# Two-layer encoder: Fourier mixing, bidirectional state-space mixing, gated feed-forward networks

A Trainium2 kernel in Tile, and a series of changes to it. Each change is traced through the code, then its result is given.

The kernel keeps the residual `hT` in SBUF and runs four stages: Fourier mixing, a feed-forward network, a bidirectional state-space layer in eight head groups, and a second feed-forward network with the final norm. `weights` loads fp32 blocks on the sync queue and splits each into a rounded F32R part `wh` and a remainder `wl`; `mm3` then adds three matmul products in PSUM. `const`, `wpool` and `npool` stay open throughout, while each stage opens its own pools and closes them at its end. In the state-space stage `later` and `slot_done` decide the order in which the code issues the pieces of neighbouring groups between the projections. Tracked tile dependencies order the engines, and tiles of one tag share `bufs` slots.

## The inputs

The reference program's inputs, by name, type and shape:

~~~text
x: float32 [1, 256, 2048]
meta_tokens: float32 [16, 2048]
norm_mix_w: float32 [2, 2048]
norm_ffn_w: float32 [2, 2048]
norm_final_w: float32 [2048]
fnet_w_out: float32 [1, 2048, 2048]
ssd_w_in: float32 [1, 2048, 10368]
ssd_conv_w: float32 [1, 5, 6144]
ssd_conv_b: float32 [1, 6144]
ssd_dt_bias: float32 [1, 2, 64]
ssd_a_log: float32 [1, 2, 64]
ssd_d: float32 [1, 64]
ssd_norm_w: float32 [1, 4096]
ssd_w_out: float32 [1, 4096, 2048]
ffn_w_gate: float32 [2, 2048, 5632]
ffn_w_up: float32 [2, 2048, 5632]
ffn_w_down: float32 [2, 5632, 2048]
~~~

## The kernel

This version passes the check below.

~~~python
from contextlib import ExitStack
import numpy as np
import concourse.bacc as bacc
import concourse.bass as bass
import concourse.tile as tile
from concourse import mybir
from concourse._compat import with_exitstack
from concourse.bass_utils import run_bass_kernel_spmd
F32 = mybir.dt.float32
F32R = mybir.dt.float32r
I32 = mybir.dt.int32
AF = mybir.ActivationFunctionType
ALU = mybir.AluOpType
PSUM = bass.MemoryType.PSUM
DRAM = bass.MemoryType.DRAM
P = 128
D = 2048
NB = D // P
NM = 16
KM = 64 + NM
S = 256
L = NM + S
FG = 8
FD = D // FG
NK = L // 2 + 1
DI = 4096
HD = 64
H = 64
G = 8
HG = H // G
NST = 128
DFF = 5632
NF = DFF // P
EPS = 1e-6
CA = (NM, NM + P)
CB = (NM + P, L)
XC, BC, CC = 0, DI, DI + G * NST
NRAW, NSP = 3, 4
RUN = 1024
LINE = 128
HC = 8
NEG = -1.0e30
@with_exitstack
def encoder(ctx: ExitStack, tc: tile.TileContext, I, out):
    nc = tc.nc
    V, SC, GP, PE = nc.vector, nc.scalar, nc.gpsimd, nc.tensor
    const = ctx.enter_context(tc.tile_pool(name="const", bufs=1))
    wpool = ctx.enter_context(tc.tile_pool(name="wpool", bufs=1))
    npool = ctx.enter_context(tc.tile_pool(name="npool", bufs=1))
    pmm = ctx.enter_context(tc.tile_pool(name="pmm", bufs=4, space=PSUM))
    ptp = ctx.enter_context(tc.tile_pool(name="ptp", bufs=4, space=PSUM))
    dram = ctx.enter_context(tc.tile_pool(name="dram", bufs=1, space=DRAM))
    def mmtile():
        return pmm.tile([P, 512], F32, tag="mm", name="mm")
    def tptile():
        return ptp.tile([P, 512], F32, tag="tp", name="tp")
    const.tile([P, LINE - 32], F32, name="pad")
    hT = const.tile([P, NB, L], F32, name="hT")
    gh = const.tile([P, NB, L], F32R, name="gh")
    gl = const.tile([P, NB, L], F32R, name="gl")
    ident = const.tile([P, P], F32, name="ident")
    ones = const.tile([P, P], F32, name="ones")
    cols = const.tile([P, 4 * P], F32, name="cols")
    def col(i):
        return cols[:, i : i + 1]
    def wmix(i, b):
        return col(i * NB + b)
    def wffn(i, b):
        return col(32 + i * NB + b)
    def weights(src, k0, nk, c0, ncol, place=LINE // 8):
        w = wpool.tile([P, nk, ncol], F32, tag="w", name="w", bufs=NRAW)
        k1 = RUN // ncol
        nc.sync.dma_start(w.rearrange("p (u k) c -> p u (k c)", k=k1),
                          src[k0 // k1 : (k0 + nk) // k1, c0 // ncol].rearrange("u p x -> p u x"))
        parts = []
        n = min(nk, RUN // ncol)
        for k in range(0, nk, n):
            ks = slice(k, k + n)
            wh, wl = (wpool.tile([P, RUN + LINE // 2], F32R, tag=t, name=t, bufs=NSP)[:, place : place + n * ncol]
                      .rearrange("p (k c) -> p k c", c=ncol) for t in ("wh", "wl"))
            with tc.high_priority(offset=70):
                SC.copy(wh, w[:, ks, :])
                V.tensor_tensor(out=wl, in0=w[:, ks, :], in1=wh.bitcast(F32), op=ALU.subtract)
            parts.append((wh, wl))
        return parts
    def mm3(ps, lhs, rhs, start, stop):
        PE.matmul(ps, lhs[0], rhs[0], start=start, stop=False)
        PE.matmul(ps, lhs[0], rhs[1], start=False, stop=False)
        PE.matmul(ps, lhs[1], rhs[0], start=False, stop=stop)
    def wsl(u, k, c0=0, n=P):
        each = u[0][0].shape[1]
        return tuple(x[:, k % each, c0 : c0 + n] for x in u[k // each])
    gh1, gl1 = (x.rearrange("p b t -> p (b t)")[:, : NB * S].rearrange("p (b t) -> p b t", t=S) for x in (gh, gl))
    def gsl(k, a, b=L):
        if (a, b) == (NM, L):
            return gh1[:, k, :], gl1[:, k, :]
        return gh[:, k, a:b], gl[:, k, a:b]
    def gemm_in(src, c0, lo):
        n = L - lo
        pss = [mmtile(), mmtile()]
        for k0 in (0, 8):
            u = weights(src, k0, 8, c0, 256)
            for k in range(8):
                for j in range(2):
                    mm3(pss[j][:, :n], wsl(u, k, j * P), gsl(k0 + k, lo), k0 + k == 0, k0 + k == NB - 1)
        return pss
    def rsqrt(pool, x, n, tag):
        yi = pool.tile([P, n], I32, tag=tag + "i", name=tag + "i")
        t = pool.tile([P, n], F32, tag=tag + "t", name=tag + "t")
        y = pool.tile([P, n], F32, tag=tag + "y", name=tag + "y")
        V.tensor_scalar(out=yi, in0=x.bitcast(I32), scalar1=1, scalar2=None, op0=ALU.logical_shift_right)
        V.tensor_scalar(out=y.bitcast(I32), in0=yi, scalar1=-1.0, scalar2=float(0x5F3759DF),
                        op0=ALU.mult, op1=ALU.add)
        for it in range(3):
            V.tensor_tensor(out=t, in0=y, in1=y, op=ALU.mult)
            V.scalar_tensor_tensor(out=t, in0=t, scalar=-0.5, in1=x, op0=ALU.mult, op1=ALU.mult)
            V.scalar_tensor_tensor(out=y, in0=t, scalar=1.5, in1=y, op0=ALU.add, op1=ALU.mult)
        return y
    rbc = npool.tile([P, L], F32, name="rbc")
    ssq = npool.tile([P, L], F32, name="ssq")
    npool.tile([P, L], F32, tag="sq", name="sq", bufs=1)
    npool.tile([P, L], I32, tag="nyi", name="nyi")
    npool.tile([P, LINE // 2], F32, name="pad2")
    def norm_block(b, wcol, lo):
        high, low = gsl(b, lo)
        SC.activation(high, hT[:, b, lo:], AF.Identity, bias=0.0, scale=wcol)
        V.scalar_tensor_tensor(out=low, in0=hT[:, b, lo:], scalar=wcol,
                               in1=high.bitcast(F32), op0=ALU.mult, op1=ALU.subtract)
        if b == 0:
            SC.activation(ssq[:, lo:], hT[:, b, lo:], AF.Square)
        else:
            sq = npool.tile([P, L], F32, tag="sq", name="sq", bufs=1)
            SC.activation(sq[:, lo:], hT[:, b, lo:], AF.Square)
            GP.tensor_tensor(out=ssq[:, lo:], in0=ssq[:, lo:], in1=sq[:, lo:], op=ALU.add)
    def norm_scale(lo):
        ps = tptile()
        PE.matmul(ps[:, : L - lo], ones, ssq[:, lo:], start=True, stop=True)
        x = npool.tile([P, L], F32, tag="sq", name="nx", bufs=1)
        V.tensor_scalar(out=x[:, lo:], in0=ps[:, : L - lo], scalar1=1.0 / D, scalar2=EPS,
                        op0=ALU.mult, op1=ALU.add)
        yi = npool.tile([P, L], I32, tag="nyi", name="nyi")
        t = npool.tile([P, L], F32, tag="nyi", name="nt")
        y = rbc
        V.tensor_scalar(out=yi[:, lo:], in0=x[:, lo:].bitcast(I32), scalar1=1, scalar2=None,
                        op0=ALU.logical_shift_right)
        V.tensor_scalar(out=y[:, lo:].bitcast(I32), in0=yi[:, lo:], scalar1=-1.0, scalar2=float(0x5F3759DF),
                        op0=ALU.mult, op1=ALU.add)
        for it in range(3):
            V.tensor_tensor(out=t[:, lo:], in0=y[:, lo:], in1=y[:, lo:], op=ALU.mult)
            V.scalar_tensor_tensor(out=t[:, lo:], in0=t[:, lo:], scalar=-0.5, in1=x[:, lo:],
                                   op0=ALU.mult, op1=ALU.mult)
            V.scalar_tensor_tensor(out=y[:, lo:], in0=t[:, lo:], scalar=1.5, in1=y[:, lo:],
                                   op0=ALU.add, op1=ALU.mult)
    with ExitStack() as fx:
        early = fx.enter_context(tc.tile_pool(name="early", bufs=1))
        x = early.tile([P, 2, D], F32, name="x")
        xm = early.tile([KM, D], F32, name="xm")
        feat = early.tile([P, 2, 2, FD], F32, name="feat")
        rows = early.tile([P, 4, P], F32, name="rows")
        xm3 = early.tile([KM, D], F32R, name="xm3")
        fth = early.tile([P, 2, 2, FD], F32R, name="fth")
        ftl = early.tile([P, 2, 2, FD], F32R, name="ftl")
        fh = early.tile([P, NB, L], F32R, name="fh")
        fl = early.tile([P, NB, L], F32R, name="fl")
        tok = early.tile([P, 2, L], F32, name="tok")
        tokM = early.tile([KM, L], F32, name="tokM")
        tm3 = early.tile([KM, L], F32R, name="tm3")
        th = early.tile([P, 2, L], F32R, name="th")
        tl = early.tile([P, 2, L], F32R, name="tl")
        xh = fh.rearrange("p b t -> p (b t)")[:, : 2 * D].rearrange("p (c d) -> p c d", c=2)
        xl = fl.rearrange("p b t -> p (b t)")[:, : 2 * D].rearrange("p (c d) -> p c d", c=2)
        xin = I["x"][0]
        GP.memset(xm, 0.0)
        V.memset(ones, 1.0)
        SC.dma_start(ident, I["c_ident"])
        for q in range(4):
            nc.sync.dma_start(x[:, 0, q * 512 : (q + 1) * 512], xin[0:P, q * 512 : (q + 1) * 512])
        for i in range(3):
            nc.sync.dma_start(xm[32 * i : 32 * i + NM, :], I["meta_tokens"])
        for q in range(4):
            nc.sync.dma_start(x[:, 1, q * 512 : (q + 1) * 512], xin[P : 2 * P, q * 512 : (q + 1) * 512])
        nc.sync.dma_start(rows, I["vectors"].rearrange("(i r) p -> r i p", r=P))
        nc.sync.dma_start(tok, I["c_tok"])
        nc.sync.dma_start(tokM, I["c_tokm"])
        nc.sync.dma_start(feat, I["c_feat"])
        def high(c, qs):
            SC.copy(xh[:, c, qs], x[:, c, qs])
            GP.tensor_tensor(out=xl[:, c, qs], in0=x[:, c, qs], in1=xh[:, c, qs].bitcast(F32), op=ALU.subtract)
        def highM(qs):
            SC.copy(xm3[:, qs], xm[:, qs])
            GP.tensor_tensor(out=xm3[64:KM, qs], in0=xm[64:KM, qs], in1=xm3[64:KM, qs].bitcast(F32), op=ALU.subtract)
        def transposes(c, q):
            ps = tptile()
            for j in range(4):
                b = 4 * q + j
                PE.transpose(ps[:, j * P : (j + 1) * P], x[:, c, b * P : (b + 1) * P], ident)
            return ps
        def residual(c, q, ps):
            lo = (CA, CB)[c][0]
            SC.copy(hT[:, 4 * q : 4 * q + 4, lo : lo + P], ps.rearrange("p (b t) -> p b t", t=P))
        quarters = [slice(q * 512, (q + 1) * 512) for q in range(4)]
        ms3 = early.tile([P, 3], F32, name="ms3")
        bst = early.tile([P, 2, 4, 6], F32, name="bst")
        mv = early.tile([P, 2, 2], F32, name="mv")
        ssm = early.tile([P, 1], F32, name="ssm")
        V.memset(ms3, 1.0)
        def mean_square(c):
            V.bn_aggr(out=mv[:, c, :], in_=bst[:, c])
            V.scalar_tensor_tensor(out=ms3[:, c : c + 1], in0=mv[:, c, 0:1], scalar=mv[:, c, 0:1],
                                   in1=mv[:, c, 1:2], op0=ALU.mult, op1=ALU.add)
        def table(c, r):
            SC.activation(th[:, c, :], tok[:, c, :], AF.Identity, bias=0.0, scale=r)
            V.scalar_tensor_tensor(out=tl[:, c, :], in0=tok[:, c, :], scalar=r, in1=th[:, c, :].bitcast(F32),
                                   op0=ALU.mult, op1=ALU.subtract)
        with tc.manual_schedule():
            pss = []
            for q, qs in enumerate(quarters):
                V.bn_stats(out=bst[:, 0, q, :], in_=x[:, 0, qs])
                pss.append(transposes(0, q))
                high(0, qs)
            mean_square(0)
            V.tensor_scalar(out=ms3[:, 0:1], in0=ms3[:, 0:1], scalar1=EPS, scalar2=None, op0=ALU.add)
            rA = rsqrt(early, ms3[:, 0:1], 1, "rA")
            residual(0, 0, pss[0])
            residual(0, 1, pss[1])
            SC.activation(gl.rearrange("p b t -> p (b t)")[:KM, :D], xm, AF.Square, accum_out=ssm[:KM])
            residual(0, 2, pss[2])
            residual(0, 3, pss[3])
            ps = mmtile()
            for b in range(NB):
                PE.transpose(ps[:, b * NM : (b + 1) * NM], xm[:NM, b * P : (b + 1) * P], ident[:NM, :NM])
            SC.copy(hT[:, :, 0:NM], ps[:, : NB * NM].rearrange("p (b t) -> p b t", t=NM))
            pss = []
            for q, qs in enumerate(quarters):
                V.bn_stats(out=bst[:, 1, q, :], in_=x[:, 1, qs])
                pss.append(transposes(1, q))
            high(1, quarters[0])
            residual(1, 0, pss[0])
            residual(1, 1, pss[1])
            ps = mmtile()
            for i in range(4):
                PE.transpose(ps[:, i * P : (i + 1) * P], rows[:, i, :], ident)
            mean_square(1)
            V.tensor_scalar(out=ms3[:KM, 2:3], in0=ssm[:KM], scalar1=1.0 / D, scalar2=None, op0=ALU.mult)
            V.tensor_scalar(out=ms3[:, 1:3], in0=ms3[:, 1:3], scalar1=EPS, scalar2=None, op0=ALU.add)
            table(0, rA)
            rB = rsqrt(early, ms3[:, 1:3], 2, "rB")
            highM(quarters[0])
            SC.copy(cols, ps)
            residual(1, 2, pss[2])
            residual(1, 3, pss[3])
            table(1, rB[:, 0:1])
            SC.activation(tm3, tokM, AF.Identity, bias=0.0, scale=rB[:KM, 1:2])
            V.scalar_tensor_tensor(out=tm3[32 : 32 + NM, :], in0=tokM[32 : 32 + NM, :],
                                   scalar=rB[32 : 32 + NM, 1:2], in1=tm3[32 : 32 + NM, :].bitcast(F32),
                                   op0=ALU.mult, op1=ALU.subtract)
            high(1, quarters[1])
            highM(quarters[1])
            for b0, nb in ((0, 8), (8, 4), (12, 4)):
                bl = range(b0, b0 + nb)
                pss = [mmtile() if b % 2 else tptile() for b in bl]
                for c in range(2):
                    for b, ps in zip(bl, pss):
                        bs = slice(b * P, (b + 1) * P)
                        mm3(ps[:, :L], (xh[:, c, bs], xl[:, c, bs]), (th[:, c, :], tl[:, c, :]), c == 0, False)
                        if c == 1:
                            PE.matmul(ps[:, :L], xm3[:, bs], tm3, start=False, stop=True)
                for b, ps in zip(bl, pss):
                    if b in (0, 4):
                        high(1, quarters[b // 4 + 2])
                        highM(quarters[b // 4 + 2])
                    if b == 8:
                        SC.copy(fth, feat)
                        V.tensor_tensor(out=ftl, in0=feat, in1=fth.bitcast(F32), op=ALU.subtract)
                    SC.activation(gh[:, b, :], ps[:, :L], AF.Identity, bias=0.0, scale=wmix(0, b))
                    V.scalar_tensor_tensor(out=gl[:, b, :], in0=ps[:, :L], scalar=wmix(0, b),
                                           in1=gh[:, b, :].bitcast(F32), op0=ALU.mult, op1=ALU.subtract)
        vh4 = gh.rearrange("p (u b) k -> p u b k", b=2)
        vl4 = gl.rearrange("p (u b) k -> p u b k", b=2)
        fh4 = fh.rearrange("p (u b) t -> p u b t", b=2)
        fl4 = fl.rearrange("p (u b) t -> p u b t", b=2)
        for g0, ng in ((0, 3), (3, 3), (6, 2)):
            gs = slice(g0, g0 + ng)
            for j in range(2):
                js = slice(j * P, (j + 1) * P)
                pa, pb = mmtile(), mmtile()
                for i, (pi, ks) in enumerate(((pa, slice(0, NK + 1)), (pb, slice(NK - 1, L)))):
                    for kb in range(2):
                        mm3(pi[:, : ng * (ks.stop - ks.start)], (fth[:, i, kb, js], ftl[:, i, kb, js]),
                            (vh4[:, gs, kb, ks], vl4[:, gs, kb, ks]), kb == 0, kb == 1)
                room = x[:, j, :]
                sb = room[:, : ng * (NK - 2)].rearrange("p (u k) -> p u k", k=NK - 2)
                f = room[:, 512 : 512 + ng * L].rearrange("p (u t) -> p u t", t=L)
                pav = pa[:, : ng * (NK + 1)].rearrange("p (u k) -> p u k", k=NK + 1)
                SC.copy(sb, pb[:, : ng * (NK - 1)].rearrange("p (u k) -> p u k", k=NK - 1)[:, :, 1:])
                SC.copy(f[:, :, 0 : NK : NK - 1], pav[:, :, 0 : NK : NK - 1])
                V.tensor_tensor(out=f[:, :, 1 : NK - 1], in0=pav[:, :, 1 : NK - 1], in1=sb, op=ALU.subtract)
                V.tensor_tensor(out=f[:, :, L - 1 : NK - 1 : -1], in0=pav[:, :, 1 : NK - 1], in1=sb, op=ALU.add)
                SC.copy(fh4[:, gs, j, :], f)
                V.tensor_tensor(out=fl4[:, gs, j, :], in0=f, in1=fh4[:, gs, j, :].bitcast(F32), op=ALU.subtract)
        for mp in range(NB // 2):
            pss = [mmtile(), mmtile()]
            for k0 in (0, 8):
                u = weights(I["fnet_w_out"], k0, 8, mp * 256, 256)
                for k in range(8):
                    for j in range(2):
                        mm3(pss[j][:, :L], wsl(u, k, j * P), (fh[:, k0 + k, :], fl[:, k0 + k, :]),
                            k0 + k == 0, k0 + k == NB - 1)
            for j in range(2):
                m = 2 * mp + j
                V.tensor_tensor(out=hT[:, m, :], in0=pss[j][:, :L], in1=hT[:, m, :], op=ALU.add)
                norm_block(m, wffn(0, m), 0)
    def swiglu(layer, lo, tmp, pieces, down):
        n = L - lo
        wg, wu = I["ffn_w_gate"][layer], I["ffn_w_up"][layer]
        pending, f0 = None, 0
        for nf in pieces:
            hh = tmp.tile([P, HC, n + -n % 64], F32R, tag="hh", name="hh", bufs=2)[:, :, :n]
            hl = tmp.tile([P, HC, n + -n % 64], F32R, tag="hl", name="hl", bufs=2)[:, :, :n]
            for fp in range(nf // 2):
                c0 = (f0 + 2 * fp) * P
                s2 = []
                gate = gemm_in(wg, c0, lo)
                if c0 == 0:
                    norm_scale(lo)
                for ps in gate:
                    t1 = tmp.tile([P, n], F32, tag="t1", name="t1", bufs=2)
                    V.tensor_tensor(out=t1, in0=ps[:, :n], in1=rbc[:, lo:], op=ALU.mult)
                    s1 = tmp.tile([P, n], F32, tag="s1", name="s1", bufs=3)
                    SC.activation(s1, t1, AF.Silu)
                    GP.tensor_tensor(out=s1, in0=s1, in1=rbc[:, lo:], op=ALU.mult)
                    s2.append(s1)
                for j, ps in enumerate(gemm_in(wu, c0, lo)):
                    f = 2 * fp + j
                    t2 = tmp.tile([P, n], F32, tag="t2", name="t2", bufs=2)
                    V.tensor_tensor(out=t2, in0=ps[:, :n], in1=s2[j], op=ALU.mult)
                    SC.copy(hh[:, f, :], t2)
                    GP.tensor_tensor(out=hl[:, f, :], in0=t2, in1=hh[:, f, :].bitcast(F32), op=ALU.subtract)
            if pending is not None:
                down(*pending)
            pending = (f0, nf, hh, hl)
            f0 += nf
        down(*pending)
    with ExitStack() as fx:
        tmp = fx.enter_context(tc.tile_pool(name="ffn0", bufs=1))
        def down0(f0, nf, hh, hl):
            for mp in range(NB // 2):
                pss = [mmtile(), mmtile()]
                u = weights(I["w_down0"], f0, nf, mp * 256, 256)
                for k in range(nf):
                    for j in range(2):
                        mm3(pss[j][:, :L], wsl(u, k, j * P), (hh[:, k, :], hl[:, k, :]), k == 0, k == nf - 1)
                for j in range(2):
                    m = 2 * mp + j
                    V.tensor_tensor(out=hT[:, m, :], in0=pss[j][:, :L], in1=hT[:, m, :], op=ALU.add)
                    if f0 + nf == NF:
                        norm_block(m, wmix(1, m), 0)
        swiglu(0, 0, tmp, (4, 8, 8, 8, 8, 8), down0)
    with ExitStack() as fx:
        sc0 = fx.enter_context(tc.tile_pool(name="ssdc", bufs=1))
        w_out = I["ssd_w_out"]
        tm = sc0.tile([P, 5, P], F32, name="tm")
        tmM = sc0.tile([NM, H], F32, name="tmM")
        decA = sc0.tile([P, H], F32, name="decA")
        dsk = sc0.tile([P, H], F32, name="dsk")
        rtok = sc0.tile([P, 2 + 2 * 8], F32, name="rtok")[:, 0:2]
        scr = dram.tile([P, 2 * P], F32, name="scr")
        GP.dma_start(dsk, I["ssd_d"][0].partition_broadcast(P))
        sp = fx.enter_context(tc.tile_pool(name="ssd", bufs=1))
        so = fx.enter_context(tc.tile_pool(name="ssdo", bufs=1))
        def heads(ap, n=P):
            return ap.unsqueeze(2).broadcast_to([n, HG, HD])
        def byhead(ap):
            return ap.rearrange("p (e d) -> p e d", d=HD)
        def pbtile():
            return sp.tile([P, HG * P], F32, tag="pb", name="pb", bufs=4)
        sched = {}
        clock = [0]
        def later(n, fn):
            sched.setdefault(clock[0] + n, []).append(fn)
        def slot_done():
            for fn in sched.pop(clock[0], []):
                fn()
            clock[0] += 1
        def step_sizes():
            u = weights(I["w_dt"], 0, NB, 0, P)
            ps = mmtile()
            for k in range(NB):
                mm3(ps[:, :L], wsl(u, k), gsl(k, 0), k == 0, k == NB - 1)
            norm_scale(0)
            pr = tptile()
            PE.matmul(pr[:, 0:1], ssq[:, CA[0] : CA[1]], ones[:, 0:1], start=True, stop=True)
            PE.matmul(pr[:, 1:2], ssq[:, CB[0] : CB[1]], ones[:, 0:1], start=True, stop=True)
            mst = sc0.tile([P, 2], F32, name="mst")
            V.tensor_scalar(out=mst, in0=pr[:, 0:2], scalar1=1.0 / D, scalar2=EPS, op0=ALU.mult, op1=ALU.add)
            rt = rsqrt(sc0, mst, 2, "rt")
            V.tensor_copy(rtok, rt)
            room = [pbtile()[:, : 3 * L].rearrange("p (i t) -> p i t", t=L) for i in range(4)]
            v, t, q, y, dt, dA, ld, incl, pq, q1, t2, t3 = [room[i // 3][:, i % 3, :] for i in range(12)]
            V.tensor_tensor(out=v, in0=ps[:, :L], in1=rbc, op=ALU.mult)
            V.tensor_scalar(out=v, in0=v, scalar1=col(64), scalar2=None, op0=ALU.add)
            acol = sc0.tile([P, 1], F32, name="acol")
            SC.activation(acol, col(65), AF.Exp)
            V.scalar_tensor_tensor(out=t, in0=v, scalar=-1.0, in1=v, op0=ALU.mult, op1=ALU.max)
            SC.activation(t, t, AF.Exp, scale=-1.0)
            V.tensor_scalar(out=q, in0=t, scalar1=2.0, scalar2=None, op0=ALU.add)
            V.reciprocal(q, q)
            V.tensor_tensor(out=t, in0=t, in1=q, op=ALU.mult)
            V.tensor_tensor(out=q, in0=t, in1=t, op=ALU.mult)
            V.tensor_scalar(out=y, in0=q, scalar1=1.0 / 15.0, scalar2=None, op0=ALU.mult)
            for c in (13, 11, 9, 7, 5, 3):
                V.scalar_tensor_tensor(out=y, in0=y, scalar=1.0 / c, in1=q, op0=ALU.add, op1=ALU.mult)
            V.scalar_tensor_tensor(out=y, in0=y, scalar=1.0, in1=t, op0=ALU.add, op1=ALU.mult)
            V.tensor_scalar(out=v, in0=v, scalar1=0.0, scalar2=None, op0=ALU.max)
            V.scalar_tensor_tensor(out=dt, in0=y, scalar=2.0, in1=v, op0=ALU.mult, op1=ALU.add)
            V.tensor_scalar(out=dA, in0=dt, scalar1=acol, scalar2=-1.0, op0=ALU.mult, op1=ALU.mult)
            V.tensor_scalar(out=dt, in0=dt, scalar1=1.0e-37, scalar2=None, op0=ALU.max)
            SC.activation(ld, dt, AF.Ln)
            for a, b in ((0, NM), CA, CB):
                V.tensor_tensor_scan(out=incl[:, a:b], data0=ones[:, : b - a], data1=dA[:, a:b], initial=0.0,
                                     op0=ALU.mult, op1=ALU.add)
            V.tensor_copy(pq[0:H, :], incl[0:H, :])
            V.memset(pq[H:, :], 0.0)
            for a, b in (CA, CB):
                V.tensor_copy(pq[H:, a + 1 : b], incl[H:, a : b - 1])
            GP.dma_start(scr, pq[:, NM:])
            totM, totA = incl[:, NM - 1 : NM], incl[:, CA[1] - 1 : CA[1]]
            V.tensor_tensor(out=q1[0:H], in0=ld[0:H], in1=pq[0:H], op=ALU.subtract)
            V.tensor_tensor(out=q1[H:], in0=ld[H:], in1=pq[H:], op=ALU.add)
            a0, a1 = CA
            b0, b1 = CB
            SC.activation(t2[0:H, 0:NM], q1[0:H, 0:NM], AF.Exp, bias=totM[0:H])
            SC.activation(t2[0:H, a0:a1], q1[0:H, a0:a1], AF.Exp, bias=totA[0:H])
            SC.activation(t2[H:, a0:a1], pq[H:, a0:a1], AF.Exp, bias=totA[H:], scale=-1.0)
            SC.activation(t2[0:H, b0:b1], pq[0:H, b0:b1], AF.Exp)
            SC.activation(t2[H:, b0:b1], q1[H:, b0:b1], AF.Exp)
            SC.activation(t3[0:H, a0:a1], pq[0:H, a0:a1], AF.Exp)
            def to_tok():
                ps = tptile()
                PE.transpose(ps[:, 0:P], q1[:, a0:a1], ident)
                PE.transpose(ps[:, P : 2 * P], q1[:, b0:b1], ident)
                V.tensor_copy(tm[:, 0:2, :], ps[:, : 2 * P].rearrange("p (c h) -> p c h", h=P))
                ps = tptile()
                PE.transpose(ps[:, 0:P], t2[:, a0:a1], ident)
                PE.transpose(ps[:, P : 2 * P], t2[:, b0:b1], ident)
                PE.transpose(ps[:, 2 * P : 2 * P + H], t3[0:H, a0:a1], ident[:H, :H])
                V.tensor_copy(tm[:, 2:4, :], ps[:, : 2 * P].rearrange("p (c h) -> p c h", h=P))
                V.tensor_copy(tm[:, 4, 0:H], ps[:, 2 * P : 2 * P + H])
                ps = tptile()
                PE.transpose(ps[:NM, 0:H], t2[0:H, 0:NM], ident[:H, :H])
                eA = v[0:H, 0:H]
                V.tensor_scalar(out=eA, in0=ident[:H, :H], scalar1=t3[0:H, a1 - 1 : a1], scalar2=None, op0=ALU.mult)
                PE.matmul(ps[:, H : 2 * H], ones[:H, :], eA, start=True, stop=True)
                V.tensor_copy(tmM, ps[:NM, :H])
                V.tensor_copy(decA, ps[:, H : 2 * H])
            later(2, to_tok)
        def conv(ps, blk, lo, dst):
            n = L - lo
            u = so.tile([P, L], F32, tag="cu", name="cu", bufs=2)
            V.tensor_tensor(out=u[:, :n], in0=ps[:, :n], in1=rbc[:, lo:], op=ALU.mult)
            a = so.tile([P, L], F32, tag="ca", name="ca", bufs=2)
            def w(j):
                return col(114 + j * 48 + blk)
            SC.activation(a[:, :n], u[:, :n], AF.Identity, bias=col(66 + blk), scale=w(2))
            for j, (o0, o1, i0) in ((0, (2, n, 0)), (1, (1, n, 0)), (3, (0, n - 1, 1)), (4, (0, n - 2, 2))):
                V.scalar_tensor_tensor(out=a[:, o0:o1], in0=u[:, i0 : i0 + o1 - o0], scalar=w(j),
                                       in1=a[:, o0:o1], op0=ALU.mult, op1=ALU.add)
            SC.activation(dst, a[:, :n], AF.Silu)
        def to_tokens(src, dst, dstM):
            ps = tptile()
            PE.transpose(ps[:, 0:P], src[:, CA[0] : CA[1]], ident)
            PE.transpose(ps[:, P : 2 * P], src[:, CB[0] : CB[1]], ident)
            PE.transpose(ps[:NM, 2 * P : 3 * P], src[:, 0:NM], ident)
            SC.copy(dst, ps[:, : 2 * P].rearrange("p (c d) -> p c d", d=P))
            SC.copy(dstM, ps[:NM, 2 * P : 3 * P])
        def out_group(gi, q, yh, yl):
            u = weights(w_out, gi * 4, 4, q * 512, 512)
            for jp in range(2):
                pss = [mmtile(), mmtile()]
                for k in range(4):
                    for j in range(2):
                        mm3(pss[j][:, :S], wsl(u, k, (2 * jp + j) * P), (yh[:, k, :], yl[:, k, :]), k == 0, k == 3)
                for j, ps in enumerate(pss):
                    m = 4 * q + 2 * jp + j
                    V.tensor_tensor(out=hT[:, m, NM:], in0=ps[:, :S], in1=hT[:, m, NM:], op=ALU.add)
                    if gi == G - 1:
                        norm_block(m, wffn(1, m), NM)
        def group_rest(gi, cT, btok, btokM, xt, xtM, zs, cb):
            gj = gi % 2
            fo, bo = gi * HG, H + gi * HG
            bt, btM, ct = btok[:, gj], btokM[:, gj, :], cT[:, gj, 2:]
            kern = {}
            def kernels(c):
                for d in range(2):
                    pb = pbs[gi, c, d]
                    o, sgn = ((fo, 1.0), (bo, -1.0))[d]
                    for e in range(HG):
                        SC.activation(pb[:, e, :], pb[:, e, :], AF.Exp, bias=tm[:, c, o + e : o + e + 1], scale=sgn)
                k = pbs[gi, c, 0]
                V.tensor_tensor(out=k, in0=k, in1=pbs[gi, c, 1], op=ALU.add)
                V.tensor_tensor(out=k, in0=k, in1=cb[:, c, :].unsqueeze(1).broadcast_to([P, HG, P]),
                                op=ALU.mult)
                kern[c] = k
            xw = sp.tile([P, 2, 512], F32, tag="xw", name="xw", bufs=1)
            xwM = xtM
            st = sp.tile([P, 3, 512], F32, tag="st", name="st", bufs=1)
            def weigh():
                GP.tensor_tensor(out=byhead(xw[:, 0, :]), in0=byhead(xt[:, 0, :]),
                                 in1=heads(tm[:, 2, fo : fo + HG]), op=ALU.mult)
                GP.tensor_tensor(out=byhead(xw[:, 1, :]), in0=byhead(xt[:, 1, :]),
                                 in1=heads(tm[:, 3, bo : bo + HG]), op=ALU.mult)
                GP.tensor_tensor(out=byhead(xwM), in0=byhead(xtM), in1=heads(tmM[:, fo : fo + HG], NM), op=ALU.mult)
            def states():
                ps = tptile()
                PE.matmul(ps, btM, xwM, start=True, stop=True)
                SC.copy(st[:, 0, :], ps)
                ps = tptile()
                PE.matmul(ps, bt[:, 0, :], xw[:, 0, :], start=True, stop=True)
                GP.tensor_tensor(out=byhead(st[:, 1, :]), in0=byhead(st[:, 0, :]),
                                 in1=heads(decA[:, fo : fo + HG]), op=ALU.mult)
                V.tensor_tensor(out=st[:, 1, :], in0=ps, in1=st[:, 1, :], op=ALU.add)
                ps = tptile()
                PE.matmul(ps, bt[:, 1, :], xw[:, 1, :], start=True, stop=True)
                SC.copy(st[:, 2, :], ps)
            sums = so.tile([P, 2], F32, tag="sums", name="sums", bufs=2)
            gated = []
            def mix(c):
                if c == 0:
                    gated.append(sp.tile([P, 2, 512], F32, tag="yg", name="yg", bufs=1))
                cs = slice(c * P, (c + 1) * P)
                yc = gated[0][:, c, :]
                po = tptile()
                PE.matmul(po, ct[:, cs], st[:, c, :], start=True, stop=True)
                V.tensor_tensor(out=byhead(yc), in0=byhead(po),
                                in1=heads(tm[:, 4 if c == 0 else 3, fo : fo + HG]), op=ALU.mult)
                xd = sp.tile([P, 512], F32, tag="xd", name="xd", bufs=1)
                GP.tensor_tensor(out=byhead(xd), in0=byhead(xt[:, c, :]),
                                 in1=heads(dsk[:, fo : fo + HG]), op=ALU.mult)
                if c == 0:
                    po = tptile()
                    PE.matmul(po, ct[:, cs], st[:, 2, :], start=True, stop=True)
                    yb = sp.tile([P, 512], F32, tag="yb", name="yb", bufs=1)
                    V.tensor_tensor(out=byhead(yb), in0=byhead(po),
                                    in1=heads(tm[:, 2, bo : bo + HG]), op=ALU.mult)
                    GP.tensor_tensor(out=xd, in0=xd, in1=yb, op=ALU.add)
                V.tensor_tensor(out=yc, in0=yc, in1=xd, op=ALU.add)
                py = tptile()
                for e in range(HG):
                    PE.matmul(py[:, e * HD : (e + 1) * HD], kern[c][:, e, :],
                              xt[:, c, e * HD : (e + 1) * HD], start=True, stop=True)
                V.tensor_tensor(out=yc, in0=py, in1=yc, op=ALU.add)
                V.tensor_tensor(out=yc, in0=yc, in1=zs[:, c, :], op=ALU.mult)
                sqj = sp.tile([P, 512], F32, tag="yb", name="sqj", bufs=1)
                SC.activation(sqj, yc, AF.Square, accum_out=sums[:, c : c + 1])
            yh = sp.tile([P, 4, S], F32R, tag="yh", name="yh", bufs=2)
            yl = sp.tile([P, 4, S], F32R, tag="yl", name="yl", bufs=2)
            def norm():
                V.tensor_scalar(out=sums, in0=sums, scalar1=1.0 / 512, scalar2=EPS, op0=ALU.mult, op1=ALU.add)
                rg = rsqrt(so, sums, 2, "rg")
                later(1, lambda: back(rg))
            def back(rg):
                dg = sp.tile([P, 2, P], F32, tag="dg", name="dg", bufs=1)
                V.tensor_tensor(out=dg, in0=ident.unsqueeze(1).broadcast_to([P, 2, P]),
                                in1=rg.unsqueeze(2).broadcast_to([P, 2, P]), op=ALU.mult)
                for c in range(2):
                    ps = tptile()
                    for j in range(4):
                        PE.matmul(ps[:, j * P : (j + 1) * P], gated[0][:, c, j * P : (j + 1) * P], dg[:, c, :],
                                  start=True, stop=True)
                    for j in range(4):
                        pj, wj = ps[:, j * P : (j + 1) * P], col(354 + 4 * gi + j)
                        yhj = yh[:, j, c * P : (c + 1) * P]
                        SC.activation(yhj, pj, AF.Identity, bias=0.0, scale=wj)
                        V.scalar_tensor_tensor(out=yl[:, j, c * P : (c + 1) * P], in0=pj, scalar=wj,
                                               in1=yhj.bitcast(F32), op0=ALU.mult, op1=ALU.subtract)
            drop(gi)
            weigh()
            kernels(0)
            later(1, states)
            later(1, lambda: kernels(1))
            later(2, lambda: mix(0))
            later(3, lambda: mix(1))
            if gi + 1 < G:
                later(3, lambda: decays(gi + 1))
            later(4, norm)
            return yh, yl
        def decays(gi):
            for c in range(2):
                for d in range(2):
                    pb = pbtile().rearrange("p (e l) -> p e l", l=P)
                    GP.dma_start(pb, scr[d * H + gi * HG : d * H + (gi + 1) * HG, c * P : (c + 1) * P]
                                 .partition_broadcast(P))
                    pbs[gi, c, d] = pb
        def drop(gi):
            for c in range(2):
                for d in range(2):
                    pb = pbs[gi, c, d]
                    sgn = 1 if d == 0 else -1
                    GP.affine_select(out=pb, in_=pb, pattern=[[0, HG], [sgn, P]], compare_op=ALU.is_ge,
                                     fill=sgn * NEG, base=0, channel_multiplier=-sgn)
        step_sizes()
        slot_done()
        outs, pbs = {}, {}
        later(2, lambda: decays(0))
        for gi in range(G):
            if gi % 2 == 0:
                bT = so.tile([P, 2, L], F32, tag="bT", name="bT", bufs=2)
                cT = so.tile([P, 2, S + 2], F32, tag="cT", name="cT", bufs=1)
                btok = sp.tile([P, 2, 2, P], F32, tag="btok", name="btok", bufs=2)
                btokM = sp.tile([NM, 2, P], F32, tag="btokM", name="btokM", bufs=2)
                for j, ps in enumerate(gemm_in(I["w_xbc"], BC + gi * P, 0)):
                    conv(ps, 32 + gi + j, 0, bT[:, j, :])
                    later(1, lambda j=j, bT=bT, btok=btok, btokM=btokM:
                          to_tokens(bT[:, j, :], btok[:, j], btokM[:, j, :]))
                slot_done()
                for j, ps in enumerate(gemm_in(I["w_xbc"], CC + gi * P, NM - 2)):
                    conv(ps, 40 + gi + j, NM - 2, cT[:, j, :])
                slot_done()
            xt = sp.tile([P, 2, 512], F32, tag="xt", name="xt", bufs=2)
            xtM = sp.tile([NM, 512], F32, tag="xtM", name="xtM", bufs=1)
            cb = sp.tile([P, 2, P], F32, tag="cb", name="cb", bufs=1)
            def source_target(gj=gi % 2, cb=cb, bT=bT, cT=cT):
                ps = tptile()
                for c, (a, b) in enumerate((CA, CB)):
                    PE.matmul(ps[:, c * P : (c + 1) * P], bT[:, gj, a:b], cT[:, gj, 2 + c * P : 2 + (c + 1) * P],
                              start=True, stop=True)
                SC.copy(cb, ps[:, : 2 * P].rearrange("p (c l) -> p c l", l=P))
            later(1, source_target)
            for h2 in range(2):
                for j, ps in enumerate(gemm_in(I["w_xbc"], XC + gi * 512 + h2 * 256, 0)):
                    bj = 2 * h2 + j
                    xs = so.tile([P, L], F32, tag="xs", name="xs", bufs=4)
                    conv(ps, 4 * gi + bj, 0, xs)
                    later(1, lambda xs=xs, xt=xt, xtM=xtM, bj=bj:
                          to_tokens(xs, xt[:, :, bj * P : (bj + 1) * P], xtM[:, bj * P : (bj + 1) * P]))
                slot_done()
            zs = sp.tile([P, 2, 512], F32, tag="zs", name="zs", bufs=1)
            pz = [mmtile(), mmtile()]
            for k in range(NB):
                if k % 4 == 0:
                    u = weights(I["w_z"], k, 4, gi * 512, 512, 0)
                for c, (a, b) in enumerate((CA, CB)):
                    mm3(pz[c], gsl(k, a, b), wsl(u, k % 4, 0, 512), k == 0, k == NB - 1)
            for c in range(2):
                SC.activation(zs[:, c, :], pz[c], AF.Silu, scale=rtok[:, c : c + 1])
            rest = (gi, cT, btok, btokM, xt, xtM, zs, cb)
            later(0, lambda rest=rest: outs.__setitem__(rest[0], group_rest(*rest)))
            slot_done()
            for go in (gi - 2, gi - 1) if gi == G - 1 else (gi - 2,):
                if go >= 0:
                    for h2 in range(2):
                        for q in (2 * h2, 2 * h2 + 1):
                            out_group(go, q, *outs[go])
                            if go == G - 2 and h2 == 1:
                                slot_done()
                        if not (go == G - 2 and h2 == 1):
                            slot_done()
        while sched:
            slot_done()
        for q in range(4):
            out_group(G - 1, q, *outs[G - 1])
    with ExitStack() as fx:
        tmp = fx.enter_context(tc.tile_pool(name="ffn1", bufs=1))
        htok = tmp.tile([P, 2, D], F32, name="htok")
        fw = tmp.tile([P, D], F32, name="fw")
        GP.dma_start(fw, I["norm_final_w"].partition_broadcast(P))
        sqj = tmp.tile([P, 512], F32, name="fsq")
        small = tmp.tile([P, LINE], F32, name="fsmall")
        sums = small[:, 0:8].rearrange("p (c q) -> p c q", c=2)
        ms = small[:, 8:10]
        def down1(f0, nf, hh, hl):
            if f0 == 0:
                for q in range(4):
                    for c, (a, b) in enumerate((CA, CB)):
                        ps = tptile()
                        for j in range(4):
                            PE.transpose(ps[:, j * P : (j + 1) * P], hT[:, 4 * q + j, a:b], ident)
                        SC.copy(htok[:, c, q * 512 : (q + 1) * 512], ps)
            last = f0 + nf == NF
            def add(c, q, pd):
                hc = htok[:, c, q * 512 : (q + 1) * 512]
                V.tensor_tensor(out=hc, in0=pd, in1=hc, op=ALU.add)
                if last:
                    SC.activation(sqj, hc, AF.Square, accum_out=sums[:, c, q : q + 1])
                    if c == 0:
                        V.tensor_tensor(out=hc, in0=hc, in1=fw[:, q * 512 : (q + 1) * 512], op=ALU.mult)
            def product(c, q, us, pd, ks):
                ts = slice(c * P, (c + 1) * P)
                for k in ks:
                    mm3(pd, (hh[:, k, ts], hl[:, k, ts]), wsl(us[k // 4], k % 4, 0, 512), k == 0, k == nf - 1)
            def units(q):
                return [weights(I["w_down1"], f0 + k0, min(4, nf), q * 512, 512, 0) for k0 in range(0, nf, 4)]
            if not last:
                for q in range(4):
                    us = units(q)
                    pds = [mmtile(), mmtile()]
                    for k in range(nf):
                        for c in range(2):
                            product(c, q, us, pds[c], (k,))
                    for c in range(2):
                        add(c, q, pds[c])
                return
            us = [units(q) for q in range(4)]
            for c in range(2):
                for q in range(4):
                    pd = mmtile()
                    product(c, q, us[q], pd, range(nf))
                    add(c, q, pd)
                final_norm(c)
        def final_norm(c):
            mc = ms[:, c : c + 1]
            V.tensor_reduce(out=mc, in_=sums[:, c, :], op=ALU.add, axis=mybir.AxisListType.X)
            V.tensor_scalar(out=mc, in0=mc, scalar1=1.0 / D, scalar2=EPS, op0=ALU.mult, op1=ALU.add)
            rf = rsqrt(tmp, mc, 1, f"rf{c}")
            for q in range(4):
                qs = slice(q * 512, (q + 1) * 512)
                hc = htok[:, c, qs]
                if c == 1:
                    V.scalar_tensor_tensor(out=hc, in0=hc, scalar=rf, in1=fw[:, qs], op0=ALU.mult, op1=ALU.mult)
                else:
                    SC.activation(hc, hc, AF.Identity, bias=0.0, scale=rf)
                nc.sync.dma_start(out[0, c * P : (c + 1) * P, qs], hc)
        swiglu(1, NM, tmp, (8, 8, 8, 8, 8, 2, 2), down1)
def tables():
    t = np.arange(L)[:, None]
    k = np.arange(NK)[None, :]
    th = 2 * np.pi * ((t * k) % L) / L
    s = 1.0 / np.sqrt(L * FD)
    tk = np.concatenate([np.cos(th), np.sin(th[:, 1 : NK - 1])], 1) * s
    tok = tk[NM:].reshape(2, P, L).transpose(1, 0, 2)
    tokm = np.zeros((KM, L))
    for i in range(3):
        tokm[32 * i : 32 * i + NM] = tk[:NM]
    d = np.arange(FD)
    ph = 2 * np.pi * ((d[:, None] * d[None, :]) % FD) / FD
    feat = np.stack([np.cos(ph), np.sin(ph)], 0).reshape(2, 2, P, FD).transpose(2, 0, 1, 3)
    c = {"c_ident": np.eye(P), "c_tok": tok, "c_tokm": tokm, "c_feat": feat}
    return {n: np.ascontiguousarray(a, dtype=np.float32) for n, a in c.items()}
_PLAIN = ["x", "meta_tokens", "norm_final_w", "ssd_d"]
_VECTORS = ["norm_mix_w", "norm_ffn_w", "ssd_dt_bias", "ssd_a_log", "ssd_conv_b", "ssd_conv_w", "ssd_norm_w"]
def blocks(w, ncol):
    k = RUN // ncol
    m = w.reshape(*w.shape[:-2], w.shape[-2] // (k * P), k, P, w.shape[-1] // ncol, ncol)
    m = np.moveaxis(m, (-2, -3, -4), (-4, -3, -2))
    return np.ascontiguousarray(m).reshape(*m.shape[:-2], RUN)
def arrays_of(inputs):
    inputs = {n: np.asarray(v) for n, v in inputs.items()}
    a = {n: np.ascontiguousarray(inputs[n]) for n in _PLAIN}
    w = inputs["ssd_w_in"][0]
    a["fnet_w_out"] = blocks(inputs["fnet_w_out"][0], 256)
    a["w_z"] = blocks(w[:, :DI], 512)
    a["w_xbc"] = blocks(w[:, DI : -2 * H], 256)
    a["w_dt"] = blocks(w[:, -2 * H :], P)
    a["ssd_w_out"] = blocks(inputs["ssd_w_out"][0], 512)
    a["ffn_w_gate"] = blocks(inputs["ffn_w_gate"], 256)
    a["ffn_w_up"] = blocks(inputs["ffn_w_up"], 256)
    a["w_down0"] = blocks(inputs["ffn_w_down"][0], 256)
    a["w_down1"] = blocks(inputs["ffn_w_down"][1], 512)
    v = np.concatenate([inputs[n].reshape(-1, P) for n in _VECTORS], 0)
    a["vectors"] = np.concatenate([v, np.zeros((4 * P - v.shape[0], P), v.dtype)], 0)
    a.update(tables())
    return a
def kernel(**inputs):
    arrays = arrays_of(inputs)
    nc = bacc.Bacc("TRN2", target_bir_lowering=False, num_devices=1)
    I = {n: nc.dram_tensor(n, a.shape, mybir.dt.from_np(a.dtype), kind="ExternalInput").ap()
         for n, a in arrays.items()}
    out = nc.dram_tensor("out", (1, S, D), F32, kind="ExternalOutput").ap()
    with tile.TileContext(nc) as tc:
        encoder(tc, I, out)
    r = run_bass_kernel_spmd(nc, [arrays], core_ids=[0])
    return r.results[0]["out"]
~~~

## The check

Each version is built for the chip and then run in the instruction-level simulator with its race detector on. The run must end, and the outputs must be finite and agree with the reference within bounds. A version can fail by a data race (a PSUM bank conflict among them), a semaphore race, a deadlock, NaN or inf, wrong values, a read of memory that it has not written, or a refusal by the build. The simulator fills memory that was never written with NaN and refuses most reads of bytes that still belong to an earlier tile. Tile gives a tile its slot at its first write; tiles of one tag take their slots in the order in which the code first writes them, while other ready work may be reordered; a deadlock over slots is found when the kernel is built.

## Change 1, to the kernel above

~~~diff
--- before.py
+++ after.py
@@ -67,7 +67,7 @@
         return col(i * NB + b)
     def wffn(i, b):
         return col(32 + i * NB + b)
-    def weights(src, k0, nk, c0, ncol, place=LINE // 8):
+    def weights(src, k0, nk, c0, ncol):
         w = wpool.tile([P, nk, ncol], F32, tag="w", name="w", bufs=NRAW)
         k1 = RUN // ncol
         nc.sync.dma_start(w.rearrange("p (u k) c -> p u (k c)", k=k1),
@@ -76,8 +76,8 @@
         n = min(nk, RUN // ncol)
         for k in range(0, nk, n):
             ks = slice(k, k + n)
-            wh, wl = (wpool.tile([P, RUN + LINE // 2], F32R, tag=t, name=t, bufs=NSP)[:, place : place + n * ncol]
-                      .rearrange("p (k c) -> p k c", c=ncol) for t in ("wh", "wl"))
+            wh = wpool.tile([P, n, ncol], F32R, tag="wh", name="wh", bufs=NSP)
+            wl = wpool.tile([P, n, ncol], F32R, tag="wl", name="wl", bufs=NSP)
             with tc.high_priority(offset=70):
                 SC.copy(wh, w[:, ks, :])
                 V.tensor_tensor(out=wl, in0=w[:, ks, :], in1=wh.bitcast(F32), op=ALU.subtract)
@@ -502,7 +502,7 @@
                                 op=ALU.mult)
                 kern[c] = k
             xw = sp.tile([P, 2, 512], F32, tag="xw", name="xw", bufs=1)
-            xwM = xtM
+            xwM = sp.tile([NM, 512], F32, tag="xwM", name="xwM", bufs=1)
             st = sp.tile([P, 3, 512], F32, tag="st", name="st", bufs=1)
             def weigh():
                 GP.tensor_tensor(out=byhead(xw[:, 0, :]), in0=byhead(xt[:, 0, :]),
@@ -638,7 +638,7 @@
             pz = [mmtile(), mmtile()]
             for k in range(NB):
                 if k % 4 == 0:
-                    u = weights(I["w_z"], k, 4, gi * 512, 512, 0)
+                    u = weights(I["w_z"], k, 4, gi * 512, 512)
                 for c, (a, b) in enumerate((CA, CB)):
                     mm3(pz[c], gsl(k, a, b), wsl(u, k % 4, 0, 512), k == 0, k == NB - 1)
             for c in range(2):
@@ -689,7 +689,7 @@
                 for k in ks:
                     mm3(pd, (hh[:, k, ts], hl[:, k, ts]), wsl(us[k // 4], k % 4, 0, 512), k == 0, k == nf - 1)
             def units(q):
-                return [weights(I["w_down1"], f0 + k0, min(4, nf), q * 512, 512, 0) for k0 in range(0, nf, 4)]
+                return [weights(I["w_down1"], f0 + k0, min(4, nf), q * 512, 512) for k0 in range(0, nf, 4)]
             if not last:
                 for q in range(4):
                     us = units(q)
~~~

The change gives `wh` and `wl` tiles of exactly `[P, n, ncol]`, dropping the `place` offset, and gives `xwM` its own `sp` tile instead of sharing `xtM`. Two things are to be checked: whether `wsl` still picks the right block from `wh` and `wl` for every `nk` and `ncol`, and whether the pools open during the SSD stage, with `xwM` added, fit in a partition of SBUF.

`weights` sets `n = min(nk, RUN // ncol)`. Its calls give 8 blocks of 128 columns, 4 of 256 or 2 of 512, so n·ncol is 1,024 in every call and both tags keep one tile size. `wsl` takes `each = u[0][0].shape[1]`, which is now the tile's own n, and reads block `k % each` of `u[k // each]`. Block 5 at 256 columns is block 1 of part 1, the part cut by `ks = slice(k, k + n)` at k = 4.

With rows rounded up to 32 bytes, `const` takes 55,680 bytes of a partition, `npool` 4,608, `ssdc` 3,584 and `ssdo` 15,296. `wpool` takes three `w` slots of 8,192 and eight split slots of 4,096, in all 57,344. `xwM` adds 2,048 to `ssd`, giving 75,776. The sum is 212,288, the same as in the kernel above, which builds; the Trainium skill's SBUF page leaves 224 - 16 = 208 KiB, or 212,992.

`weigh` writes `xwM`, and `states` reads it one `slot_done` later. The next group's `weigh` is at least three `slot_done` calls later, so the single slot is released in order.

Verdict: it passes the check.

Result: the version passed the check.

## Change 2, on top of change 1

~~~diff
--- before.py
+++ after.py
@@ -522,7 +522,7 @@
                 ps = tptile()
                 PE.matmul(ps, bt[:, 1, :], xw[:, 1, :], start=True, stop=True)
                 SC.copy(st[:, 2, :], ps)
-            sums = so.tile([P, 2], F32, tag="sums", name="sums", bufs=2)
+            sums = sp.tile([P, 2], F32, tag="sums", name="sums", bufs=2)
             gated = []
             def mix(c):
                 if c == 0:
@@ -556,7 +556,7 @@
             yl = sp.tile([P, 4, S], F32R, tag="yl", name="yl", bufs=2)
             def norm():
                 V.tensor_scalar(out=sums, in0=sums, scalar1=1.0 / 512, scalar2=EPS, op0=ALU.mult, op1=ALU.add)
-                rg = rsqrt(so, sums, 2, "rg")
+                rg = rsqrt(sp, sums, 2, "rg")
                 later(1, lambda: back(rg))
             def back(rg):
                 dg = sp.tile([P, 2, P], F32, tag="dg", name="dg", bufs=1)
~~~

The change moves `sums` and the three `rsqrt` tiles tagged `rg` from the pool `so` to the pool `sp`. Two things are to be checked: whether `sp` and `so` together still fit in SBUF after the move, and whether the single-buffered `rg` result is read by `back` for one group before `norm` of the next group needs that slot.

`sums` and the `rg` tiles have two 4-byte columns, 8 bytes, rounded up to 32. Two `sums` slots and one slot each for `rgi`, `rgt` and `rgy` make 160 bytes. The move takes `ssd` from 75,776 to 75,936 and `ssdo` from 15,296 to 15,136. With `const` at 55,680, `wpool` at 57,344, `npool` at 4,608 and `ssdc` at 3,584, the sum is 212,288 bytes, the same as before the move. A partition offers about 224 - 16 = 208 KiB. Both pools are entered in the same `fx` and close together, so the tiles live as long in one as in the other.

Let `group_rest` run at clock c. `later(4, norm)` writes the `rg` tiles at c + 4, and `later(1, lambda: back(rg))` inside it puts the read, the product into `dg`, at c + 5.

The next group passes two `slot_done` calls in its `h2` loop, and its `zs` slot is c + 3 or later. Its `norm` therefore comes at c + 7 or later. The code reads `rg` before the next first write of that tag, so the single slot is released in order.

Verdict: it passes the check.

Result: the version passed the check.

## Change 3, to the kernel above

~~~diff
--- before.py
+++ after.py
@@ -502,7 +502,7 @@
                                 op=ALU.mult)
                 kern[c] = k
             xw = sp.tile([P, 2, 512], F32, tag="xw", name="xw", bufs=1)
-            xwM = xtM
+            xwM = sp.tile([NM, 512], F32, tag="xwM", name="xwM", bufs=1)
             st = sp.tile([P, 3, 512], F32, tag="st", name="st", bufs=1)
             def weigh():
                 GP.tensor_tensor(out=byhead(xw[:, 0, :]), in0=byhead(xt[:, 0, :]),
@@ -522,7 +522,7 @@
                 ps = tptile()
                 PE.matmul(ps, bt[:, 1, :], xw[:, 1, :], start=True, stop=True)
                 SC.copy(st[:, 2, :], ps)
-            sums = so.tile([P, 2], F32, tag="sums", name="sums", bufs=2)
+            sums = sp.tile([P, 2], F32, tag="sums", name="sums", bufs=2)
             gated = []
             def mix(c):
                 if c == 0:
~~~

The change gives `xwM` its own `sp` tile instead of writing over `xtM`, and moves `sums` from `so` to `sp`. Two things are to be checked: whether `sums` keeps both columns from `mix` until `norm` and `rsqrt` have read them, and whether the SSD pools with the added `xwM` fit in SBUF beside `const`, `wpool` and `npool`.

`mix` fills one column per call through `accum_out=sums[:, c : c + 1]`, at `later(2, lambda: mix(0))` and `later(3, lambda: mix(1))`. `later(4, norm)` then rescales both columns in place, and `rsqrt` reads them as `x`. The tag has `bufs=2` in either pool, and the next group's `mix(0)` is issued after this `norm`. The columns survive until they are read, so that place is sound.

`xwM` is `[NM, 512]` in fp32: 2,048 bytes reserved on every partition. The base `ssd` pool of 73,728 grows by these and by 64 for the two `sums` slots, to 75,840. `wpool` holds three `w` slots of 8,192 and eight split slots of 1,088 values, 4,352 bytes, so 59,392. `const` takes 55,680, `npool` 4,608 and `ssdc` 3,584.

Together that is 199,104 of the 208 KiB, 212,992 bytes, that remain of 224 KiB after the 16 KiB of descriptor scratch. `ssdo` opens last and finds at most 13,888 bytes. Without `sums` it still needs 15,232: `bT`, `cT`, `cu`, `ca`, `xs` and `rg`. It lacks at least 1,344 bytes, so the build refuses the pool.

Verdict: the build refuses it.

Result: the version was refused by the build.

~~~text
ValueError: Not enough space for pool "ssdo" with 14.875 kb per partition, max_allocated=0 in MemoryType.SB. There was 13.40625 kb per partition left
  Pool allocated at kernel.py:370
  line 770, in kernel: encoder(tc, I, out)
~~~
